# A change to a kernel

A Trainium2 kernel in Tile. Each change is traced through the code before it is run; then its result is given, and at the end why.

## The inputs

From the reference program:

~~~python
D_MODEL = 2048
BATCH = 1
SEQ = 512
DEPTH = 1
DN_HEADS = D_MODEL // 256
DN_HEAD_DIM = 128
DN_DIM = DN_HEADS * DN_HEAD_DIM
CONV_WIDTH = 4
CHUNK = 64
DF_HEADS = D_MODEL // 512
DF_HEAD_DIM = 128
DF_DIM = DF_HEADS * 2 * DF_HEAD_DIM
Q_BLOCK = 128
NUM_BUCKETS = 32
MAX_DISTANCE = 128
D_FF = 4 * D_MODEL
IN_COLS = 4 * DN_DIM + 2 * DN_HEADS + 3 * DF_DIM
MIX_WIDTH = DN_DIM + DF_DIM
kernel_name = "hybrid_gdn_diffattn_block"
_drawn_inputs = setup_inputs
def setup_inputs(seed: int = 0) -> dict:
    key = jax.random.key(seed)
    ks = jax.random.split(key, 20)
    f32 = jnp.float32
    nrm = lambda k, shape, s: jax.random.normal(k, shape, f32) * s
    x = jax.random.normal(ks[0], (BATCH, SEQ, D_MODEL), f32)
    attn_norm = 1.0 + nrm(ks[1], (DEPTH, D_MODEL), 0.02)
    w_in = nrm(ks[2], (DEPTH, D_MODEL, IN_COLS), D_MODEL ** -0.5)
    conv_w = nrm(ks[3], (DEPTH, CONV_WIDTH, 3 * DN_DIM), CONV_WIDTH ** -0.5)
    a_log = jnp.log(jax.random.uniform(ks[4], (DEPTH, DN_HEADS), f32, 1.0, 16.0))
    dt = jnp.exp(jax.random.uniform(ks[5], (DEPTH, DN_HEADS), f32, math.log(1e-3), math.log(1e-1)))
    dt_bias = dt + jnp.log(-jnp.expm1(-dt))
    dn_norm = 1.0 + nrm(ks[6], (DEPTH, DN_HEAD_DIM), 0.02)
    lambda_q1 = nrm(ks[7], (DEPTH, DF_HEAD_DIM), 0.1)
    lambda_k1 = nrm(ks[8], (DEPTH, DF_HEAD_DIM), 0.1)
    lambda_q2 = nrm(ks[9], (DEPTH, DF_HEAD_DIM), 0.1)
    lambda_k2 = nrm(ks[10], (DEPTH, DF_HEAD_DIM), 0.1)
    df_norm = 1.0 + nrm(ks[11], (DEPTH, 2 * DF_HEAD_DIM), 0.02)
    rel_bias = nrm(ks[12], (NUM_BUCKETS, DF_HEADS), 0.2)
    w_o = nrm(ks[13], (DEPTH, MIX_WIDTH, D_MODEL), MIX_WIDTH ** -0.5)
    mlp_norm = 1.0 + nrm(ks[14], (DEPTH, D_MODEL), 0.02)
    w_up = nrm(ks[15], (DEPTH, D_MODEL, D_FF), D_MODEL ** -0.5)
    w_down = nrm(ks[16], (DEPTH, D_FF, D_MODEL), D_FF ** -0.5)
    final_norm = 1.0 + nrm(ks[17], (D_MODEL,), 0.02)
    return {"x": x, "attn_norm": attn_norm, "w_in": w_in, "conv_w": conv_w,
            "a_log": a_log, "dt_bias": dt_bias, "dn_norm": dn_norm,
            "lambda_q1": lambda_q1, "lambda_k1": lambda_k1,
            "lambda_q2": lambda_q2, "lambda_k2": lambda_k2, "df_norm": df_norm,
            "rel_bias": rel_bias, "w_o": w_o, "mlp_norm": mlp_norm,
            "w_up": w_up, "w_down": w_down, "final_norm": final_norm}
def setup_inputs(seed=0):
    import zlib
    import numpy as np
    out = dict(_drawn_inputs(seed))
    spreads = {}
    factors = {'dn_norm': 7.644,
     'lambda_k1': 3.53,
     'lambda_q2': 3.444,
     'df_norm': 5.601,
     'mlp_norm': 3.393,
     'final_norm': 2.819}
    for name, (base, spread) in spreads.items():
        noise = np.random.default_rng([zlib.crc32(name.encode()), seed]).standard_normal(out[name].shape)
        drawn = base * np.exp(spread * noise) if base else spread * noise
        out[name] = __import__('jax').numpy.asarray(drawn.astype(out[name].dtype))
    for name, factor in factors.items():
        out[name] = (out[name] * factor).astype(out[name].dtype)
    return out
~~~

## The kernel

This version passes the check below. Parts that the changes do not touch are left out, as marked.

~~~python
import math
from contextlib import ExitStack, nullcontext
from itertools import chain
import numpy as np
import concourse.bass as bass
import concourse.tile as tile
from concourse import mybir
from concourse._compat import with_exitstack
from concourse.masks import make_identity
F32 = mybir.dt.float32
F32R = mybir.dt.float32r
AF = mybir.ActivationFunctionType
ALU = mybir.AluOpType
AX = mybir.AxisListType.X
P = 128
S = 512
NT = S // P
D = 2048
KD = D // P
NH = 8
NF = 4
DFF = 8192
NB = 32
NEG = -1.0e30
# ... lines 25 to 31 stand in the diff
    mp = ctx.enter_context(tc.tile_pool(name="mp", bufs=1))
    bp = ctx.enter_context(tc.tile_pool(name="bp", bufs=1))
    dp = ctx.enter_context(tc.tile_pool(name="dp", bufs=1, space=bass.MemoryType.DRAM))
    ps = ctx.enter_context(tc.tile_pool(name="ps", bufs=1, space=bass.MemoryType.PSUM))
    BUFS = {"p": 10, "x": 2, "w": 8, "m": 2, "u": 16, "raw": 9, "hi": 3, "lo": 3}
    uid = [0]
    def big(tag, shape, dt=F32, nm=None):
        uid[0] += 1
        return bp.tile(shape, dt, tag=tag, bufs=BUFS[tag], name=f"{nm or tag}_{uid[0]}")
    def small(n, nm="sm", dt=F32):
        uid[0] += 1
        return mp.tile([P, n], dt, tag=f"small{n}", bufs=8, name=f"{nm}_{uid[0]}")
    def acc():
        uid[0] += 1
        return ps.tile([P, 512], F32, tag="acc", bufs=4, name=f"acc_{uid[0]}")
    def bank():
        uid[0] += 1
        return ps.tile([P, 512], F32, tag="s", bufs=4, name=f"s_{uid[0]}")
    sps = bank
    def flat(t):
# ... lines 52 to 77 stand in the diff
    G.memset(ones, 1.0)
    upper = cp.tile([P, P], F32, name="upper")
    G.affine_select(upper, ones, [[1, P]], ALU.is_ge, 0.0, base=0, channel_multiplier=-1)
    slow = cp.tile([P, P], F32, name="slow")
    G.affine_select(slow, ones, [[-1, P]], ALU.is_gt, 0.0, base=0, channel_multiplier=1)
    flip = cp.tile([P, P], F32, name="flip")
# ... lines 84 to 103 stand in the diff
    V.tensor_scalar(g_df, vec[:, 33:35], 1.0 - lam_init, None, op0=ALU.mult)
    alb = cp.tile([P, 16], F32, name="alb")
    A.dma_start(out=alb[:, 0:8], in_=bass.AP(a_log.tensor, a_log.offset, [[0, P], [1, 8]]))
    A.dma_start(out=alb[:, 8:16], in_=bass.AP(dt_bias.tensor, dt_bias.offset, [[0, P], [1, 8]]))
    ea = cp.tile([P, 8], F32, name="ea")
    A.activation(ea, alb[:, 0:8], AF.Exp)
    lp = cp.tile([P, 2], F32, name="lp")
    V.tensor_mul(lp[:, 0:1], vec[:, 35:36], vec[:, 36:37])
    V.tensor_mul(lp[:, 1:2], vec[:, 37:38], vec[:, 38:39])
    plam = sps()
    T.matmul(plam[:, 0:2], lhsT=ones, rhs=lp, start=True, stop=True)
    le = cp.tile([P, 2], F32, name="le")
    A.activation(le, plam[:, 0:2], AF.Exp)
    lam = cp.tile([P, 1], F32, name="lam")
    V.scalar_tensor_tensor(lam, le[:, 0:1], lam_init, le[:, 1:2], op0=ALU.add, op1=ALU.subtract)
    def behind(name):
        return tc.issue_after(floor[name].ins) if name in floor else nullcontext()
    def rsqrt(dst, src, n, scale, eps):
        t = small(n, "rs")
        r = V.tensor_scalar(t, src, scale, eps, op0=ALU.mult, op1=ALU.add)
        G.tensor_tensor(dst, t, mhalf[:, 0:n], op=ALU.pow)
        return r
    def load_w(src, shape, chain=True, tag="raw"):
        raw = big(tag, [P, int(np.prod(shape[1:]))])
        with tc.issue_after(last_load[0].ins) if last_load[0] else nullcontext():
            d = nc.sync.dma_start(out=raw.rearrange("p (k n) -> p k n", k=shape[1]), in_=src)
        if chain:
            last_load[0] = d
        return raw
    last_load = [None]
    def parts(raw, k, tags=("hi", "lo")):
        n = raw.shape[1]
        hi, lo = (big(t, [P, n], F32R) for t in tags)
        with behind("square"):
            A.activation(hi, raw, AF.Copy)
        with behind("mean"):
            floor["lo"] = V.tensor_sub(lo, raw, hi.bitcast(F32))
        return tuple(z.rearrange("p (k n) -> p k n", k=k) for z in (hi, lo))
    def split(src, shape, tags=("hi", "lo"), tag="raw"):
        return parts(load_w(src, shape, tag=tag), shape[1], tags)
    def split_rows(psrc, scale):
        u = big("u", [P, 2, 512], F32R)
        hi, lo = u[:, 0, :], u[:, 1, :]
# ... lines 147 to 153 left out
    def to_feature_major(rows, rstd, scales):
        r = []
        for q in range(4):
            rq = []
            for t in range(NT):
                if t % 2 == 0:
                    z = big("p" if q == 3 else "w", [P, 2, 512], nm="un")
                if t % 2:
                    with behind("square" if q else "sum"):
                        A.activation(z[:, t % 2, :], rows[t][q], AF.Copy, scale=rstd[t])
                else:
                    with behind("mean" if q else "add"):
                        V.tensor_scalar(z[:, t % 2, :], rows[t][q], rstd[t], None, op0=ALU.mult)
                rq.append(z[:, t % 2, :])
            for k in range(4 * q, 4 * q + 4):
                pt = bank()
                for t in range(NT):
                    T.transpose(pt[:, t * P:(t + 1) * P], rq[t][:, (k % 4) * P:(k % 4 + 1) * P], ident)
                r.append(split_rows(pt, scales[:, k:k + 1]))
        return r
    def rms_cols(ss, n, eps):
        tot = small(n, "tot")
        V.tensor_reduce(tot, ss.rearrange("p (n q) -> p n q", n=n), axis=AX, op=ALU.add)
        rs = small(n, "rstd")
        floor["last mean"] = rsqrt(rs, tot, n, 1.0 / D, eps)
        return rs
    def cols_steps(po, w, col, act, parts_=1, tag="raw"):
        for u in range(2):
            hi, lo = split(w[u * 1024:(u + 1) * 1024, col:col + P].rearrange("(k p) n -> p k n", p=P), [P, 8, P], tag=tag)
# ... lines 183 to 190 left out
    def rows_steps(po, w, col, n, act, ks=range(KD), by_token=0, done=None, ready=()):
        per = max(j for j in range(1, 1024 // n + 1) if len(ks) % j == 0)
        held = []
        def three(t, k, bh, bl):
            ah, al = act(k) if callable(act) else act[k]
            o = po[t][:, 0:n]
            st = slice(t * P, (t + 1) * P)
            T.matmul(o, lhsT=ah[:, st], rhs=bh, start=k == 0, stop=False)
            T.matmul(o, lhsT=ah[:, st], rhs=bl, start=False, stop=False)
            T.matmul(o, lhsT=al[:, st], rhs=bh, start=False, stop=k == KD - 1)
        for u in range(0, len(ks), per):
            r0 = ks[u] * P
            if callable(act):
                act(ks[u])
            if u // per < len(ready):
                hi, lo = ready[u // per]
            else:
                hi, lo = split(w[r0:r0 + per * P, col:col + n].rearrange("(k p) n -> p k n", p=P), [P, per, n])
            for j in range(per):
                k = ks[u + j]
                if u + j >= len(ks) - by_token:
                    held.append((k, hi[:, j, :], lo[:, j, :]))
                    continue
                for t in range(NT):
                    three(t, k, hi[:, j, :], lo[:, j, :])
                yield
        if held:
            for t in range(NT):
                for k, bh, bl in held:
                    three(t, k, bh, bl)
                done(t)
                yield
    def run(g, n=None):
        for i, _ in enumerate(g):
            if n is not None and i + 1 >= n:
                return
# ... lines 227 to 230 left out
    def staggered(*streams):
        live, step = list(streams), 0
        while live:
            for e in list(live):
                if step >= e[0] and next(e[1], live) is live:
                    live.remove(e)
            step += 1
# ... lines 238 to 246 stand in the diff
    ab = cp.tile([P, NT, 16], F32, name="ab")
# ... lines 248 to 263 stand in the diff
    beta = cp.tile([P, NH, NT], F32, name="beta")
    gg = cp.tile([P, NH, NT], F32, name="gg")
    bv = ab[:, :, 0:8].rearrange("p t h -> p h t")
    av = ab[:, :, 8:16].rearrange("p t h -> p h t")
# ... lines 268 to 271 left out
    A.activation(e1, bv, AF.Exp, scale=-1.0)
    V.tensor_scalar(e1, e1, 1.0, None, op0=ALU.add)
    V.reciprocal(beta, e1)
    xa = s32("xa")
    V.tensor_tensor(xa, av, alb[:, 8:16].unsqueeze(2).to_broadcast([P, NH, NT]), op=ALU.add)
    ex = s32("ex")
    A.activation(ex, xa, AF.Abs)
    A.activation(ex, ex, AF.Exp, scale=-1.0)
    dd = s32("dd")
    V.tensor_scalar(dd, ex, 2.0, None, op0=ALU.add)
    V.reciprocal(dd, dd)
    V.tensor_mul(ex, ex, dd)
    s2 = s32("s2")
# ... lines 285 to 289 left out
    V.scalar_tensor_tensor(dd, ex, 2.0, dd, op0=ALU.mult, op1=ALU.mult)
    V.tensor_scalar(xa, xa, 0.0, None, op0=ALU.max)
# ... lines 292 to 297 left out
    for i, m in enumerate((upper, slow, ones)):
        pg = sps()
# ... lines 300 to 303 left out
    pg = sps()
    T.transpose(pg[0:NS, 0:P], gc, ident)
    gcT = cp.tile([NS, P], F32, name="gcT")
    V.tensor_copy(gcT, pg[0:NS, 0:P])
    nc.sync.dma_start(out=gcscr, in_=gcT)
    rb = cp.tile([P, NF], F32, name="rb")
    G.memset(rb, 0.0)
    G.memset(rb[32:33, :], NEG)
    A.dma_start(out=rb[0:NB, :], in_=rel_bias)
    oh = big("m", [P, 383], nm="oh")
# ... lines 314 to 330 stand in the diff
    def bc(col, n=P):
        return col.unsqueeze(2).to_broadcast([P, NT, n])
    def b4(nm, tag="w"):
        return big(tag, [P, 8, P], nm=nm)
    def half(i):
        return slice(4 * i, 4 * i + 4)
    def delta_proj(b, st):
        st.update(b=b, heads=(2 * b, 2 * b + 1), kq=[])
        for i, hd in enumerate(st["heads"]):
            for a, off in ((0, 1024), (1, 0), (2, 2048)):
                po = acc()
                yield from cols_steps(po, W, off + hd * P, uT, 2)
                if a == 0:
                    st["kq"].append(b4("kq", "p").rearrange("p (c a) s -> p c a s", a=2))
                if a == 2 and i == 0:
                    st["vT"] = b4("vT", "p")
                dst = st["vT"][:, half(i), :] if a == 2 else st["kq"][i][:, :, a, :]
                conv_silu(po, (8, 0, 16)[a] + hd, dst)
    def delta_tail(st):
# ... lines 350 to 375 left out
        kn, qn = rn[:, 0:8], rn[:, 8:16]
# ... lines 377 to 413 left out
        X = work[:, 0, :].rearrange("p (r s) -> p r s", r=8)
# ... lines 415 to 425 left out
        st.update(dm=dm, pT=pT, kdec=kdec, tscr=tscr, nbe=nbe, qn=qn)
        yield
    def delta_scan(st):
        heads, kq, vb, dm, pT, kdec, tscr, nbe, qn = (st[k] for k in ("heads", "kq", "vT", "dm", "pT", "kdec", "tscr", "nbe", "qn"))
# ... lines 430 to 437 left out
        R = b4("R")
        yield
        R = b4("R")
        for i in range(2):
            pr = sps()
# ... lines 443 to 451 left out
        for i in range(2):
            pr = sps()
# ... lines 454 to 462 left out
        t1, R2 = t0, R
        for i in range(2):
            pt1 = sps()
            for c in range(NT):
                T.transpose(pt1[0:64, c * 64:(c + 1) * 64], ut[0:64, 4 * i + c, 0:64], ident[0:64, 0:64])
            A.activation(t1[0:64, half(i), 0:64], pt1[0:64, 0:256].rearrange("p (c s) -> p c s", c=NT), AF.Copy)
            pr = sps()
            for c in range(NT):
                T.matmul(pr[0:64, c * 64:(c + 1) * 64], lhsT=dm[:, 4 * i + c, 0:64], rhs=ut[:, 4 * i + c, 64:128], start=True, stop=True)
            A.activation(R2[0:64, half(i), 0:64], pr[0:64, 0:256].rearrange("p (c s) -> p c s", c=NT), AF.Copy)
        yield
        for i in range(2):
            pr = sps()
            for c in range(NT):
                T.matmul(pr[0:64, c * 64:(c + 1) * 64], lhsT=t1[0:64, 4 * i + c, 0:64], rhs=R2[0:64, 4 * i + c, 0:64], start=True, stop=True)
            A.activation(ut[0:64, half(i), 64:128], pr[0:64, 0:256].rearrange("p (c s) -> p c s", c=NT), AF.Copy, scale=-1.0)
        o = t0
        yield
# ... lines 481 to 486 stand in the diff
                z = big("w", [P, 1024], nm="z")
                nc.sync.dma_start(out=z, in_=szscr[st["b"]])
                z = z.rearrange("p (a t s) -> p a t s", a=2, t=NT)
# ... lines 490 to 493 left out
            else:
                p = sps()
# ... lines 496 to 500 left out
                for i, hd in enumerate(heads):
                    n = 4 * i + c
                    V.scalar_tensor_tensor(rr[i], p1[i], nbe[:, n:n + 1], vb[:, n, :], op0=ALU.mult, op1=ALU.add)
# ... lines 504 to 512 left out
            p5, p4 = ([p[:, (2 * a + i) * P:(2 * a + i + 1) * P] for i in range(2)] for a in range(2))
# ... lines 514 to 518 left out
            for i, hd in enumerate(heads):
                n = 4 * i + c
                if c == 0:
                    A.activation(S1[i], p5[i], AF.Copy)
                    A.activation(o[:, n, :], p4[i], AF.Copy)
                else:
                    if c < NT - 1:
                        V.scalar_tensor_tensor(S1[i], state[i], dec[:, 2, hd, c:c + 1], p5[i], op0=ALU.mult, op1=ALU.add)
                    V.tensor_add(o[:, n, :], p4[i], o[:, n, :])
                A.activation(junk[i], o[:, n, :], AF.Square, accum_out=oss[:, n:n + 1])
            state = S1
            yield
        fac = small(8, "fac")
        V.tensor_mul(fac, q2, oss)
        rsqrt(fac, fac, 8, 1.0 / P, 1e-6)
        for i in range(2):
# ... lines 535 to 541 stand in the diff
        yield
        yt = ut.rearrange("p (i c) s -> p i (c s)", i=2)
        for i in range(2):
            py = sps()
            for c in range(NT):
                T.transpose(py[:, c * P:(c + 1) * P], o[:, 4 * i + c, :], ident)
            A.activation(yt[:, i, :], py, AF.Identity, scale=g_dn)
        nc.sync.dma_start(out=yscr[st["b"]], in_=flat(yt))
        yield
    def attn_cols(hd, st):
        for a, c0 in (("k", C_DK), ("q", C_DQ)):
            for m in range(2):
                po = acc()
# ... lines 555 to 561 stand in the diff
        for t in range(NT):
            if t % 2 == 0:
# ... lines 564 to 571 stand in the diff
        qT, kT = st["q"], st["k"]
        on = big("w", [P, NT, 256], nm="on")
        blk = [{} for _ in range(NT)]
        ready = []
        def logits(i):
            nk = (i + 1) * P
            far = max(nk - 256, 0)
            bs = bias[:, hd, 256 - (nk - far):256]
            ee, sm = big("w", [P, 2, 512], nm="e"), []
            for m in range(2):
                pl = sps()
                T.matmul(pl[:, 0:nk], lhsT=qT[:, m, i * P:(i + 1) * P], rhs=kT[:, m, 0:nk], start=True, stop=True)
                e = ee[:, m, :]
                V.tensor_add(e[:, far:nk], pl[:, far:nk], bs)
                if far:
                    A.activation(e[:, 0:far], pl[:, 0:far], AF.Copy)
                nm = small(1, "nm")
# ... lines 589 to 609 left out
        def values(i):
# ... lines 611 to 621 left out
            ss = small(1, "ss1")
# ... lines 623 to 672 left out
    def pair_of(src, tag):
        z = big(tag, [P, 2, 2, 256], F32R, nm="op")
        A.activation(z[:, 0], src, AF.Copy)
        V.tensor_sub(z[:, 1], src, z[:, 0].bitcast(F32))
        return z
    fscr = {}
# ... lines 679 to 705 stand in the diff
    def four_steps(b, left):
        for j in range(2):
            for i in range(2):
                keep(b, f"a{i + 1}{j + 1}", left[j][:, i])
                yield
    def recall(b, name):
        z = big("w" if name in ("a12", "a22") else "u", [P, 2, 2, 256], F32R, nm="fac")
# ... lines 713 to 718 stand in the diff
            for k in range(2):
                for t in range(2):
                    st = slice(t * P, (t + 1) * P)
                    head, tail = first and n == 0 and k == 0, last_ and n == len(facs) - 1 and k == 1
                    T.matmul(bank[t], lhsT=ah[:, k, st], rhs=bh[:, k, :], start=head, stop=False, skip_group_check=True)
# ... lines 724 to 733 stand in the diff
            return f[name]
        def add(bank, half, cg, op=ALU.add):
            for t in range(2):
                dst = rows[2 * half + t][cg]
                if op == ALU.add:
# ... lines 739 to 788 stand in the diff
        if k not in mixT:
            k0 = k - k % 2
            if k0 == KD - 2:
                yt = last_y[0]
            else:
                yt = load_w(yscr[k0 // 2].rearrange("p (k n) -> p k n", k=2), [P, 2, 512]).rearrange("p (k n) -> p k n", k=2)
            for i in range(2):
                mixT[k0 + i] = split_rows(yt[:, i, :], None)
        return mixT[k]
    h = [[None] * 4 for _ in range(NT)]
    ss = small(16, "ss")
    def residual(cgp, po):
        xr = [load_w(x[0, 2 * i * P:2 * (i + 1) * P, cgp * 512:(cgp + 1) * 512].rearrange("(t p) n -> p t n", p=P), [P, 2, 512])
# ... lines 802 to 809 left out
    po = [[acc() for _ in range(NT)]]
    weave(rows_steps(po[0], w_o[0], 0, 512, mix, range(KD - 2)), att)
    run(att)
    po.append([bank() for _ in range(NT)])
# ... lines 814 to 816 left out
        one = residual(c, po[c])
        for t in range(NT):
            one(t)
    po = [acc() for _ in range(NT)]
    run(rows_steps(po, w_o[0], 2 * 512, 512, mix))
    one = residual(2, po)
    for t in range(NT):
        one(t)
    po = [bank() for _ in range(NT)]
    one = residual(3, po)
# ... lines 827 to 831 left out
    NBLK = DFF // 512
# ... lines 833 to 836 left out
    hscr = [dp.tile([P, 2, 512], F32, name=f"hscr_{i}") for i in range(8)]
    uh, uf = [], [[], []]
    for q in range(4):
        rq = []
        for t in range(NT):
            if t % 2 == 0:
                z = big("w", [P, 2, 512], nm="un")
            if t % 2:
                with behind("square" if q else "sum"):
                    A.activation(z[:, t % 2, :], h[t][q], AF.Copy, scale=rstd[t])
            else:
                with behind("mean" if q else "add"):
                    V.tensor_scalar(z[:, t % 2, :], h[t][q], rstd[t], None, op0=ALU.mult)
            rq.append(z[:, t % 2, :])
        for k in range(4 * q, 4 * q + 4):
            pt = bank()
            for t in range(NT):
                T.transpose(pt[:, t * P:(t + 1) * P], rq[t][:, (k % 4) * P:(k % 4 + 1) * P], ident)
            z = big("u", [P, 2, 2, 256], F32R, nm="uh")
            pv, sc = pt.rearrange("p (i s) -> p i s", i=2), g_mlp[:, k:k + 1]
# ... lines 857 to 869 stand in the diff
        po = [acc() for _ in range(4)]
        for u in range(KD // 2):
            hi, lo = up_unit(u) if u else first
            for j in range(2):
                k = 2 * u + j
                ah, al = uh[k][:, :, 0, :], uh[k][:, :, 1, :]
                for c in range(4):
                    st = slice(c * P, (c + 1) * P)
                    T.matmul(po[c], lhsT=hi[:, j, st], rhs=ah, start=k == 0, stop=False)
                    T.matmul(po[c], lhsT=hi[:, j, st], rhs=al, start=False, stop=False)
                    T.matmul(po[c], lhsT=lo[:, j, st], rhs=ah, start=False, stop=k == KD - 1)
        floor.clear()
        run(u_factors())
        left = []
        for j in range(2):
            z = half_tile()
            for k in range(2):
                r = big("m", [P, 512], nm="relu")
                A.activation(r, po[2 * j + k], AF.Relu)
                A.activation(z[:, :, k, :], r.rearrange("p (i s) -> p i s", i=2), AF.Square)
            left.append(z)
        return left
    fu = {n: [None] * 8 for n in ("a11", "a12", "a22", "s1", "s2", "s3", "s4")}
    def u_factors():
        for q in range(4):
            xa, xb = uf[0][q], uf[1][q]
            a11, a21, a12, a22 = xa[:, :, 0, :], xa[:, :, 1, :], xb[:, :, 0, :], xb[:, :, 1, :]
            z = big("m", [P, 2, 2, 256], nm="s12")
            s1, s2 = z[:, 0], z[:, 1]
            def put(n, src, tag):
                o = big(tag, [P, 2, 2, 256], F32R, nm="u" + n)
                A.activation(o[:, :, 0, :], src, AF.Copy)
# ... lines 902 to 914 stand in the diff
                o = uh[k][:, 1]
                A.activation(o[:, 0, :], a21[:, i, :], AF.Copy)
                V.tensor_sub(o[:, 1, :], a21[:, i, :], o[:, 0, :].bitcast(F32))
                fu["s3"][k] = o
            yield
    def up_product(bank, name, wts, first, last_):
        for n, raw in enumerate(wts):
            bh, bl = parts(raw, 4)
            for j in range(4):
                k = 4 * n + j
                ah, al = fu[name][k][:, 0, :], fu[name][k][:, 1, :]
                for c in range(2):
                    dst, st = bank[:, c * 256:(c + 1) * 256], slice(c * P, (c + 1) * P)
                    head, tail = first and k == 0 and c == 0, last_ and k == 7
                    T.matmul(dst, lhsT=bh[:, j, st], rhs=ah, start=head, stop=False, skip_group_check=True)
# ... lines 930 to 991 stand in the diff
        fac, nxt = seven_steps(b - 1, left), []
        for _ in up_steps(b, nxt):
            next(fac, None)
        run(fac)
        left = nxt
    last_fac = four_steps(NBLK - 1, left)
    hb = []
    for i in range(8):
        z = big("p", [P, 2, 512], nm="hb")
        hb.append(z)
    h = [[hb[2 * cg + t // 2][:, t % 2, :] for cg in range(4)] for t in range(NT)]
# ... lines 1003 to 1010 stand in the diff
            down = block_steps(g, f, p, w_down[0], h)
            if g is groups[0]:
                rows_back((p, p + 2))
            if g is groups[-1] and p == 1:
                break
            for _ in down:
                next(last_fac, None)
    fac = []
# ... lines 1019 to 1025 stand in the diff
                        fac.extend([[recall(NBLK - 1, f"a{i + 1}{j + 1}") for i in range(2)] for j in range(2)])
                    r0 = 512 * (NBLK - 1) + 256 * j
                    wts[cg, j] = split(w_down[0, r0:r0 + 256, cg * 512:(cg + 1) * 512].rearrange("(k p) n -> p k n", p=P),
                                       [P, 2, 512], ("x", "x") if cg == 3 and j else ("u", "u"))
                bh, bl = wts[cg, j]
                ah, al = fac[j][t // 2]
                st = slice((t % 2) * P, (t % 2 + 1) * P)
                for k in range(2):
                    T.matmul(po, lhsT=ah[:, k, st], rhs=bh[:, k, :], start=j == 0 and k == 0, stop=False)
                    T.matmul(po, lhsT=ah[:, k, st], rhs=bl[:, k, :], start=False, stop=False)
                    T.matmul(po, lhsT=al[:, k, st], rhs=bh[:, k, :], start=False, stop=j == 1 and k == 1)
            V.tensor_add(h[t][cg], po, h[t][cg])
# ... lines 1038 to 1050 left out
    for t in range(NT):
        run(steps[t])
        ss = small(4, "ss")
# ... lines 1054 to 1058 left out
        for q in range(4):
# ... lines 1060 to 1063 left out
            else:
                A.activation(h[t][q], h[t][q], AF.Copy, scale=rs)
            nc.sync.dma_start(out=out[0, t * P:(t + 1) * P, q * 512:(q + 1) * 512], in_=h[t][q])
def _onehot():
    import math as m
    oh = np.zeros((128, 383), np.float32)
    for t in range(383):
        rel = 255 - t
        if rel < 0:
            oh[32, t] = 1.0
            continue
        b = rel if rel < 16 else min(31, 16 + int(m.log(rel / 16) / m.log(8) * 16))
        oh[b, t] += 1.0
        oh[31, t] -= 1.0
    return oh
_INS = ['x', 'attn_norm', 'w_in', 'conv_w', 'a_log', 'dt_bias', 'dn_norm', 'lambda_q1', 'lambda_k1',
        'lambda_q2', 'lambda_k2', 'df_norm', 'rel_bias', 'w_o', 'mlp_norm', 'w_up', 'w_down', 'final_norm']
def kernel(**inputs):
    import concourse.bacc as bacc
# ... lines 1083 to 1090 stand in the diff
    with tile.TileContext(nc) as tc:
        hybrid_block(tc, *args)
    r = run_bass_kernel_spmd(nc, [arrays], core_ids=[0])
    return r.results[0]["out_0_dram"]
~~~

## The check

Each version is built for the chip and then run in the instruction-level simulator with its race detector on. The run must end, and the outputs must be finite and agree with the reference within bounds. A version can fail by a data race, a semaphore race, a deadlock, NaN or inf, wrong values, a read of memory that it has not written, or a refusal by the build. The simulator fills memory that was never written with NaN and refuses most reads of bytes that still belong to an earlier tile. Tile gives a tile its slot at its first write; tiles of one tag take their slots in the order in which the code first writes them, while other ready work may be reordered; a deadlock over slots is found when the kernel is built. The race detector takes semaphore waits and drains, with what follows from them, as order. Queue order serves between TensorE's matmuls and transposes, except in the row-tile case below; on another engine it does not order a compute instruction's write after an earlier compute instruction's read, whatever the distance. It also counts as data races, when nothing orders them, two engines on one PSUM bank and 32-partition quadrant, reads included; two matmuls from different row tiles of one tiling mode into one bank and quadrant; and two Pool instructions in which different Q7 cores both read or both write the same 16 partitions, the cores being counted from each operand's start partition. A wait on an engine's compute instruction covers its earlier compute instructions. Most reads of SBUF or PSUM bytes last written under another tensor's name are refused, padding included.

## Change 1, to the kernel above

~~~diff
--- before.py
+++ after.py
@@ -25,7 +25,7 @@
 @with_exitstack
 def hybrid_block(ctx: ExitStack, tc: tile.TileContext, x, attn_norm, w_in, conv_w, a_log, dt_bias,
                  dn_norm, lq1, lk1, lq2, lk2, df_norm, rel_bias, w_o, mlp_norm, w_up, w_down,
-                 final_norm, onehot, out):
+                 final_norm, onehot, xt, cols, out):
     nc = tc.nc
     V, A, G, T = nc.vector, nc.scalar, nc.gpsimd, nc.tensor
     cp = ctx.enter_context(tc.tile_pool(name="cp", bufs=1))
@@ -52,26 +52,13 @@
         return t.rearrange("p c s -> p (c s)")
     def quad(t):
         return t.rearrange("p (c s) -> p c s", c=NT)
-    xt = []
-    for t in range(NT):
-        row = []
-        for i in range(2):
-            z = big("p", [P, 2, 512], nm="x")
-            nc.sync.dma_start(out=flat(z), in_=x[0, t * P:(t + 1) * P, i * 1024:(i + 1) * 1024])
-            row += [z[:, 0, :], z[:, 1, :]]
-        xt.append(row)
     def sumsq(src, col, on_act):
         junk = big("m", [P, 512], nm="junk")
         if on_act:
             return A.activation(junk, src, AF.Square, accum_out=col)
         else:
             return V.scalar_tensor_tensor(junk, src, 1.0, src, op0=ALU.mult, op1=ALU.mult, accum_out=col)
-    xss = []
     floor = {}
-    for t in range(NT):
-        xss.append(small(4, "ss"))
-        for q in range(4):
-            floor["mean" if q % 2 else "square"] = sumsq(xt[t][q], xss[t][:, q:q + 1], q % 2 == 0)
     ident = cp.tile([P, P], F32, name="ident")
     make_identity(nc, ident)
     ones = cp.tile([P, P], F32, name="ones")
@@ -84,20 +71,10 @@
     G.affine_select(flip, ones, [[1, P]], ALU.is_equal, 0.0, base=-(P - 1), channel_multiplier=1)
     mhalf = cp.tile([P, 16], F32, name="mhalf")
     G.memset(mhalf, -0.5)
-    vrow = cp.tile([39, P], F32, name="vrow")
-    for a, n, src in ((0, 16, attn_norm), (16, 16, mlp_norm), (32, 1, dn_norm), (33, 2, df_norm),
-                      (35, 1, lq1), (36, 1, lk1), (37, 1, lq2), (38, 1, lk2)):
-        A.dma_start(out=vrow[a:a + n, :], in_=src.rearrange("o (k p) -> (o k) p", p=P))
-    crow = cp.tile([96, P], F32, name="crow")
-    A.dma_start(out=crow, in_=conv_w[0].rearrange("j (k p) -> (j k) p", p=P))
-    pv = sps()
-    T.transpose(pv[:, 0:39], vrow, ident[:39, :39])
-    vec = cp.tile([P, 39], F32, name="vec")
-    V.tensor_copy(vec, pv[:, 0:39])
-    pc = sps()
-    T.transpose(pc[:, 0:96], crow, ident[:96, :96])
+    vec = cp.tile([P, 135], F32, name="vec")
+    nc.sync.dma_start(out=vec, in_=cols)
     cw = cp.tile([P, 96], F32, name="cw")
-    V.tensor_scalar(cw, pc[:, 0:96], 0.5, None, op0=ALU.mult)
+    V.tensor_scalar(cw, vec[:, 39:135], 0.5, None, op0=ALU.mult)
     g_attn, g_mlp, g_dn = vec[:, 0:16], vec[:, 16:32], vec[:, 32:33]
     g_df = cp.tile([P, 2], F32, name="g_df")
     lam_init = 0.8 - 0.6 * math.exp(-0.3 * 0)
@@ -238,9 +215,48 @@
             yield
     W = w_in[0]
     C_Z, C_DQ, C_DK, C_DV = 3072, 4112, 5136, 6160
-    first_z = [split(W[u * 256:(u + 1) * 256, C_Z:C_Z + 384].rearrange("(k p) n -> p k n", p=P), [P, 2, 384]) for u in range(2)]
-    uT = to_feature_major(xt, [rms_cols(ss, 1, 1e-6) for ss in xss], g_attn)
-    floor.clear()
+    xraw, uT, first_z = [], [], []
+    for u in range(KD // 2):
+        xraw.append(load_w(xt[u * 256:(u + 1) * 256, :].rearrange("(k p) n -> p k n", p=P), [P, 2, 512], tag="w"))
+        if u < 2:
+            first_z.append(load_w(W[u * 256:(u + 1) * 256, C_Z:C_Z + 384].rearrange("(k p) n -> p k n", p=P), [P, 2, 384]))
+    def scaled_rows(src, scale):
+        u = big("u", [P, 2, 512], F32R)
+        hi, lo = u[:, 0, :], u[:, 1, :]
+        A.activation(hi, src, AF.Identity, scale=scale)
+        V.scalar_tensor_tensor(lo, src, scale, hi.bitcast(F32), op0=ALU.mult, op1=ALU.subtract)
+        return hi, lo
+    def u_of(k):
+        if k not in u_made:
+            k0 = k - k % 2
+            for i in range(2):
+                u_made[k0 + i] = scaled_rows(xraw[k0 // 2][:, i * 512:(i + 1) * 512], g_attn[:, k0 + i:k0 + i + 1])
+            if k0 == 0:
+                first_z[:] = [parts(z, 2) for z in first_z]
+        return u_made[k]
+    u_made = {}
+    rsx = cp.tile([P, 2, NT], F32, name="rsx")
+    rsh = cp.tile([P, NT], F32, name="rsh")
+    rrow = cp.tile([P, 512], F32, name="rrow")
+    def row_norms():
+        for t in range(NT):
+            ss = small(4, "ss")
+            for i in range(2):
+                z = load_w(x[0, t * P:(t + 1) * P, i * 1024:(i + 1) * 1024].rearrange("p (k n) -> p k n", k=2), [P, 2, 512], tag="p")
+                for j in range(2):
+                    q = 2 * i + j
+                    sumsq(z[:, j * 512:(j + 1) * 512], ss[:, q:q + 1], q % 2 == 0)
+            tot = small(1, "tot")
+            V.tensor_reduce(tot, ss, axis=AX, op=ALU.add)
+            rsqrt(rsx[:, 0, t:t + 1], tot, 1, 1.0 / D, 1e-6)
+        V.tensor_copy(rsx[:, 1, :], rsx[:, 0, :])
+        V.tensor_scalar(rsh, rsx[:, 0, :], 0.5, None, op0=ALU.mult)
+        dg = big("m", [P, 512], nm="diag")
+        for t in range(NT):
+            V.tensor_scalar(dg[:, t * P:(t + 1) * P], ident, rsx[:, 0, t:t + 1], None, op0=ALU.mult)
+        pr = sps()
+        T.matmul(pr, lhsT=ones, rhs=dg, start=True, stop=True)
+        V.tensor_copy(rrow, pr)
     szscr = [dp.tile([P, 1024], F32, name=f"szscr_{i}") for i in range(NH // 2)]
     yscr = [dp.tile([P, 1024], F32, name=f"yscr_{i}") for i in range(KD // 2)]
     sz = [big("w", [P, 2, NT, P], nm="sz") for _ in range(4)]
@@ -248,16 +264,19 @@
     for lo_h, nh in ((0, 3), (3, 3), (6, 2)):
         n = nh * P + (16 if lo_h == 6 else 0)
         po = [bank() if lo_h == 3 else acc() for _ in range(NT)]
-        run(rows_steps(po, W, C_Z + lo_h * P, n, uT, ready=() if lo_h else first_z))
+        run(rows_steps(po, W, C_Z + lo_h * P, n, u_of if lo_h == 0 else uT, ready=() if lo_h else first_z))
+        if lo_h == 0:
+            uT += [u_made[k] for k in range(KD)]
+            row_norms()
         for t in range(NT):
             th = big("w", [P, nh * P], nm="th")
-            A.activation(th, po[t][:, 0:nh * P], AF.Tanh, scale=0.5)
+            A.activation(th, po[t][:, 0:nh * P], AF.Tanh, scale=rsh[:, t:t + 1])
             for i in range(nh):
                 hd = lo_h + i
                 V.scalar_tensor_tensor(sz[hd // 2][:, hd % 2, t, :], th[:, i * P:(i + 1) * P], 1.0,
                                        po[t][:, i * P:(i + 1) * P], op0=ALU.add, op1=ALU.mult)
             if lo_h == 6:
-                V.tensor_copy(ab[:, t, :], po[t][:, nh * P:nh * P + 16])
+                V.tensor_scalar(ab[:, t, :], po[t][:, nh * P:nh * P + 16], rsx[:, 0, t:t + 1], None, op0=ALU.mult)
     for i in range(4):
         nc.sync.dma_start(out=szscr[i], in_=sz[i].rearrange("p a t s -> p (a t s)"))
     NS = NH * NT
@@ -314,17 +333,18 @@
     A.dma_start(out=oh, in_=onehot)
     prb = sps()
     T.matmul(prb[:NF, :383], lhsT=rb, rhs=oh, start=True, stop=True)
-    rrow = big("m", [NF, 383], nm="rrow")
-    V.tensor_copy(rrow, prb[:NF, :383])
+    brow = big("m", [NF, 383], nm="brow")
+    V.tensor_copy(brow, prb[:NF, :383])
     rscr = dp.tile([NF, 383], F32, name="rscr")
-    A.dma_start(out=rscr, in_=rrow)
+    A.dma_start(out=rscr, in_=brow)
     def conv_silu(po, tile_i, dst):
         z = big("x", [P, 2, 512], nm="cv")
         c, th = z[:, 0, :], z[:, 1, :]
-        A.activation(c, po, AF.Identity, scale=cw[:, 72 + tile_i:73 + tile_i])
+        V.tensor_mul(th, po, rrow)
+        A.activation(c, th, AF.Identity, scale=cw[:, 72 + tile_i:73 + tile_i])
         for sft in (1, 2, 3):
             j = 3 - sft
-            V.scalar_tensor_tensor(c[:, sft:], po[:, 0:512 - sft], cw[:, 24 * j + tile_i:24 * j + tile_i + 1],
+            V.scalar_tensor_tensor(c[:, sft:], th[:, 0:512 - sft], cw[:, 24 * j + tile_i:24 * j + tile_i + 1],
                                    c[:, sft:], op0=ALU.mult, op1=ALU.add)
         A.activation(th, c, AF.Tanh)
         V.scalar_tensor_tensor(dst, quad(th), 1.0, quad(c), op0=ALU.add, op1=ALU.mult)
@@ -481,6 +501,8 @@
         oss, q2 = small(8, "oss"), small(8, "q2")
         V.tensor_mul(q2, qn, qn)
         V.tensor_scalar(q2, q2, 1.0 / P, None, op0=ALU.mult)
+        qr = small(8, "qr")
+        V.tensor_mul(qr, qn, rsx.rearrange("p a t -> p (a t)"))
         state = [None, None]
         for c in range(NT):
             if c == NT - 1:
@@ -535,7 +557,7 @@
             V.tensor_mul(o[:, half(i), :], o[:, half(i), :], z[:, i])
         yield
         with behind("lo"):
-            V.scalar_tensor_tensor(fac, fac, 0.5 * P ** -0.5, qn, op0=ALU.mult, op1=ALU.mult)
+            V.scalar_tensor_tensor(fac, fac, 0.5 * P ** -0.5, qr, op0=ALU.mult, op1=ALU.mult)
         for i in range(2):
             V.tensor_tensor(o[:, half(i), :], o[:, half(i), :], bc(fac[:, half(i)]), op=ALU.mult)
         yield
@@ -555,7 +577,7 @@
                 yield from cols_steps(po, W, c0 + (2 * hd + m) * P, uT, 2)
                 if m == 0:
                     st[a] = big("p", [P, 2, 512], nm="d" + a)
-                A.activation(st[a][:, m, :], po, AF.Copy, scale=1.0 if a == "k" else P ** -0.5)
+                V.scalar_tensor_tensor(st[a][:, m, :], po, 1.0 if a == "k" else P ** -0.5, rrow, op0=ALU.mult, op1=ALU.mult)
     def attn_values(pair, vt):
         po = [acc() for _ in range(NT)]
         yield from rows_steps(po, W, C_DV + pair * 512, 512, uT)
@@ -564,8 +586,8 @@
                 vh = big("p", [P, 2, 512], F32R, nm="dvh")
                 vl = big("p" if pair else "x", [P, 2, 512], F32R, nm="dvl")
             hi, lo = vh[:, t % 2, :], vl[:, t % 2, :]
-            A.activation(hi, po[t], AF.Copy)
-            V.tensor_sub(lo, po[t], hi.bitcast(F32))
+            A.activation(hi, po[t], AF.Identity, scale=rsx[:, 0, t:t + 1])
+            V.scalar_tensor_tensor(lo, po[t], rsx[:, 0, t:t + 1], hi.bitcast(F32), op0=ALU.mult, op1=ALU.subtract)
             vt.append((hi, lo))
     def attention(hd, st, vt, keep=None):
         voff = hd % 2 * 256
@@ -679,27 +701,29 @@
     def keep(b, name, src):
         z = pair_of(src, "w")
         fscr[b, name] = dp.tile([P, 1024], F32, name=f"f_{name}_{b}")
-        nc.sync.dma_start(out=fscr[b, name], in_=z.bitcast(F32).rearrange("p a k s -> p (a k s)"))
-    FACTORS = ("a11", "s1", "s2", "s4", "s3", "a12", "a22")
+        E = nc.sync if b < NBLK - 2 else G
+        E.dma_start(out=fscr[b, name], in_=z.bitcast(F32).rearrange("p a k s -> p (a k s)"))
+    def negated_less(out, a, b):
+        V.scalar_tensor_tensor(out, a, -1.0, b, op0=ALU.mult, op1=ALU.subtract)
     def seven_steps(b, left):
         a11, a21, a12, a22 = left[0][:, 0], left[0][:, 1], left[1][:, 0], left[1][:, 1]
         z = big("m", [P, 2, 2, 256], nm="s12")
         s1, s2 = z[:, 0], z[:, 1]
-        G.tensor_add(s1, a21, a22)
         keep(b, "a11", a11)
         yield
-        G.tensor_sub(s2, s1, a11)
+        keep(b, "a12", a12)
+        V.tensor_sub(s1, a21, a22)
+        yield
         keep(b, "s1", s1)
+        negated_less(s2, s1, a11)
         yield
         keep(b, "s2", s2)
         yield
-        G.tensor_sub(s1, a12, s2)
-        keep(b, "a12", a12)
-        yield
+        negated_less(s1, s2, a12)
         keep(b, "s4", s1)
         yield
-        G.tensor_sub(s2, a11, a21)
         keep(b, "a22", a22)
+        V.tensor_add(s2, a11, a21)
         yield
         keep(b, "s3", s2)
         yield
@@ -713,6 +737,12 @@
         with tc.issue_after(last_load[0].ins):
             last_load[0] = nc.sync.dma_start(out=z.bitcast(F32).rearrange("p a k s -> p (a k s)"), in_=fscr[b, name])
         return z[:, 0], z[:, 1]
+    def add_in(raws, srcs, k):
+        for z, src in zip(raws, srcs):
+            G.dma_start(out=z.rearrange("p (k n) -> p k n", k=k), in_=src.rearrange("(k p) n -> p k n", p=P), accum_op=ALU.add)
+    def sums(a, b):
+        for x1, x2 in zip(a, b):
+            V.tensor_add(x1, x1, x2)
     def product(bank, facs, wts, first, last_):
         for n, ((ah, al), raw) in enumerate(zip(facs, wts)):
             bh, bl = parts(raw, 2)
@@ -724,10 +754,11 @@
                     T.matmul(bank[t], lhsT=ah[:, k, st], rhs=bl[:, k, :], start=False, stop=False, skip_group_check=True)
                     T.matmul(bank[t], lhsT=al[:, k, st], rhs=bh[:, k, :], start=False, stop=tail, skip_group_check=True)
     def block_steps(bs, f, p, w, rows):
-        def quarter(i, j):
+        def srcs(i, j):
             c0 = 1024 * j + 512 * p
-            return [load_w(w[512 * b + 256 * i:512 * b + 256 * i + 256, c0:c0 + 512].rearrange("(k p) n -> p k n", p=P), [P, 2, 512])
-                    for b in bs]
+            return [w[512 * b + 256 * i:512 * b + 256 * i + 256, c0:c0 + 512] for b in bs]
+        def quarter(i, j, tags=("raw",) * 3):
+            return [load_w(z.rearrange("(k p) n -> p k n", p=P), [P, 2, 512], tag=t) for z, t in zip(srcs(i, j), tags)]
         def factor(name):
             if name not in f:
                 f[name] = [recall(b, name) for b in bs]
@@ -739,50 +770,44 @@
                     V.tensor_add(dst, bank[t], dst)
                 else:
                     V.tensor_sub(dst, dst, bank[t])
-        def diff(E, out, a, b):
-            for o, x1, x2 in zip(out, a, b):
-                E.tensor_sub(o, x1, x2)
+        t1 = quarter(0, 0)
         fa = factor("a11")
-        b11 = quarter(0, 0)
         X = [acc(), acc()]
-        product(X, fa, b11, True, False)
+        product(X, fa, t1, True, False)
+        add_in(t1, srcs(0, 1), 2)
         add(X, 0, p)
         yield
+        b21 = quarter(1, 0, ("x", "x", "m"))
+        fa = factor("a12")
+        Y = [bank(), bank()]
+        product(Y, fa, b21, True, True)
+        add(Y, 0, p)
+        yield
         fa = factor("s1")
-        b12 = quarter(0, 1)
-        t1 = b11
-        diff(V, t1, b12, b11)
         Z = [acc(), acc()]
         product(Z, fa, t1, True, False)
         add(Z, 1, p + 2)
         yield
+        t3 = quarter(1, 1)
         fa = factor("s2")
-        b22 = quarter(1, 1)
-        t2 = t1
-        diff(V, t2, b22, t1)
-        product(X, fa, t2, False, False)
-        add(X, 0, p + 2)
-        yield
-        product(Z, factor("s4"), b22, False, True)
-        add(Z, 0, p + 2)
-        yield
-        t3 = b12
-        diff(G, t3, b22, b12)
-        product(X, factor("s3"), t3, False, True)
-        add(X, 1, p)
+        sums(t1, t3)
+        product(X, fa, t1, False, False)
+        add(X, 0, p + 2, ALU.subtract)
+        yield
+        product(Z, factor("s4"), t3, False, True)
+        add_in(t3, srcs(0, 1), 2)
+        add(Z, 0, p + 2, ALU.subtract)
+        yield
+        fa = factor("s3")
+        product(X, fa, t3, False, True)
+        add(X, 1, p, ALU.subtract)
         add(X, 1, p + 2)
         yield
-        fa = factor("a12")
-        b21 = quarter(1, 0)
+        fa = factor("a22")
+        sums(t1, b21)
         Y = [bank(), bank()]
-        product(Y, fa, b21, True, True)
-        add(Y, 0, p)
-        yield
-        t4 = b21
-        diff(G, t4, t2, b21)
-        Y = [bank(), bank()]
-        product(Y, factor("a22"), t4, True, True)
-        add(Y, 1, p, ALU.subtract)
+        product(Y, fa, t1, True, True)
+        add(Y, 1, p)
         yield
     mixT = {}
     def mix(k):
@@ -857,13 +882,12 @@
             A.activation(z[:, :, 0, :], pv, AF.Identity, scale=sc)
             V.scalar_tensor_tensor(z[:, :, 1, :], pv, sc, z[:, :, 0, :].bitcast(F32), op0=ALU.mult, op1=ALU.subtract)
             uh.append(z)
+            if k % 2 == 0:
+                uf[k // 8].append(big("w", [P, 2, 2, 256], nm="uf"))
+            A.activation(uf[k // 8][k % 8 // 2][:, k % 2], pv, AF.Identity, scale=sc)
     for cg in range(4):
         for t in range(NT):
-            nc.sync.dma_start(out=hscr[2 * cg + t // 2][:, t % 2, :], in_=h[t][cg])
-    for k in range(KD):
-        if k % 2 == 0:
-            uf[k // 8].append(big("w", [P, 2, 2, 256], nm="uf"))
-        G.tensor_tensor(uf[k // 8][k % 8 // 2][:, k % 2], uh[k][:, :, 0, :].bitcast(F32), uh[k][:, :, 1, :].bitcast(F32), op=ALU.add)
+            G.dma_start(out=hscr[2 * cg + t // 2][:, t % 2, :], in_=h[t][cg])
     def half_tile():
         return big("w", [P, 2, 2, 256], nm="hf")
     def up_first():
@@ -902,13 +926,13 @@
                 V.tensor_sub(o[:, :, 1, :], src, o[:, :, 0, :].bitcast(F32))
                 for i in range(2):
                     fu[n][2 * q + i] = o[:, i]
-            V.tensor_add(s1, a21, a22)
+            V.tensor_sub(s1, a21, a22)
             put("s1", s1, "p")
-            V.tensor_sub(s2, s1, a11)
+            negated_less(s2, s1, a11)
             put("s2", s2, "p")
-            V.tensor_sub(s1, a12, s2)
+            negated_less(s1, s2, a12)
             put("s4", s1, "x" if q < 2 else "p")
-            V.tensor_sub(a21, a11, a21)
+            V.tensor_add(a21, a11, a21)
             for i in range(2):
                 k = 2 * q + i
                 fu["a11"][k], fu["a12"][k], fu["a22"][k] = uh[k][:, 0], uh[8 + k][:, 0], uh[8 + k][:, 1]
@@ -930,62 +954,55 @@
                     T.matmul(dst, lhsT=bh[:, j, st], rhs=al, start=False, stop=False, skip_group_check=True)
                     T.matmul(dst, lhsT=bl[:, j, st], rhs=ah, start=False, stop=tail, skip_group_check=True)
     def up_steps(b, left):
+        def srcs(i, j):
+            c0 = 512 * b + 256 * j
+            return [w_up[0, 1024 * i + 512 * n:1024 * i + 512 * n + 512, c0:c0 + 256] for n in range(2)]
         def quarter(i, j):
-            c0 = 512 * b + 256 * j
-            return [load_w(w_up[0, 1024 * i + 512 * n:1024 * i + 512 * n + 512, c0:c0 + 256].rearrange("(k p) n -> p k n", p=P), [P, 4, 256])
-                    for n in range(2)]
-        def diff(out, a, b):
-            for o, x1, x2 in zip(out, a, b):
-                V.tensor_sub(o, x1, x2)
-        def squared_relu(dst):
-            A.activation(dst, dst, AF.Relu)
+            return [load_w(z.rearrange("(k p) n -> p k n", p=P), [P, 4, 256]) for z in srcs(i, j)]
+        def squared_relu(dst, sign=1.0):
+            A.activation(dst, dst, AF.Relu, scale=sign)
             A.activation(dst, dst, AF.Square)
         flat2 = lambda z: z.rearrange("p k s -> p (k s)")
         left += [half_tile(), half_tile()]
         c11, c21, c12, c22 = (flat2(left[j][:, i]) for j in range(2) for i in range(2))
         e1, e2 = (big("w", [P, 2, 512], nm="e") for _ in range(2))
         x1, p5, u2, u3 = e1[:, 0, :], e1[:, 1, :], e2[:, 0, :], e2[:, 1, :]
-        b11 = quarter(0, 0)
-        bA = bank()
-        up_product(bA, "a11", b11, True, False)
-        A.activation(x1, bA, AF.Copy)
-        yield
-        b12 = quarter(0, 1)
-        t1 = b11
-        diff(t1, b12, b11)
-        bC = bank()
-        up_product(bC, "s1", t1, True, False)
-        A.activation(p5, bC, AF.Copy)
-        yield
-        b22 = quarter(1, 1)
-        t2 = t1
-        diff(t2, b22, t1)
-        bB = acc()
-        up_product(bB, "s2", t2, True, False)
-        V.tensor_add(u2, bB, x1)
+        t1 = quarter(0, 0)
+        X = acc()
+        up_product(X, "a11", t1, True, False)
+        add_in(t1, srcs(0, 1), 4)
+        A.activation(x1, X, AF.Copy)
         yield
         b21 = quarter(1, 0)
-        up_product(bA, "a12", b21, False, True)
-        A.activation(c11, bA, AF.Relu)
-        A.activation(c11, c11, AF.Square)
-        yield
-        t4 = b21
-        diff(t4, t2, b21)
-        bD = acc()
-        up_product(bD, "a22", t4, True, True)
-        yield
-        up_product(bC, "s4", b22, False, True)
-        V.tensor_add(c12, bC, u2)
-        squared_relu(c12)
-        yield
-        t3 = b12
-        diff(t3, b22, b12)
-        up_product(bB, "s3", t3, False, True)
-        V.tensor_add(u3, bB, x1)
-        V.tensor_sub(c21, u3, bD)
+        Y = bank()
+        up_product(Y, "a12", b21, True, True)
+        V.tensor_add(c11, Y, x1)
+        squared_relu(c11)
+        yield
+        Z = acc()
+        up_product(Z, "s1", t1, True, False)
+        A.activation(p5, Z, AF.Copy)
+        yield
+        t3 = quarter(1, 1)
+        sums(t1, t3)
+        up_product(X, "s2", t1, False, False)
+        A.activation(u2, X, AF.Copy)
+        yield
+        up_product(Z, "s4", t3, False, True)
+        add_in(t3, srcs(0, 1), 4)
+        V.tensor_add(c12, Z, u2)
+        squared_relu(c12, -1.0)
+        yield
+        up_product(X, "s3", t3, False, True)
+        A.activation(u3, X, AF.Copy)
+        V.tensor_add(c22, X, p5)
+        squared_relu(c22)
+        yield
+        sums(t1, b21)
+        Y = bank()
+        up_product(Y, "a22", t1, True, True)
+        V.tensor_sub(c21, Y, u3)
         squared_relu(c21)
-        G.tensor_add(c22, u3, p5)
-        squared_relu(c22)
         yield
     left = up_first()
     for b in range(1, NBLK):
@@ -1003,8 +1020,9 @@
     def rows_back(cgs):
         for cg in cgs:
             for i in range(2):
-                nc.sync.dma_start(out=hb[2 * cg + i], in_=hscr[2 * cg + i])
-    groups = [[b, b + 1] for b in range(0, NBLK - 2, 2)] + [[NBLK - 2]]
+                with tc.issue_after(last_load[0].ins):
+                    last_load[0] = nc.sync.dma_start(out=hb[2 * cg + i], in_=hscr[2 * cg + i])
+    groups = [[0]] + [[b, b + 1, b + 2] for b in range(1, NBLK - 3, 3)] + [[NBLK - 3, NBLK - 2]]
     for g in groups:
         f = {}
         for p in range(2):
@@ -1019,7 +1037,7 @@
     wts = {}
     def plain_steps(t):
         for cg in range(4):
-            po = acc() if cg % 2 else bank()
+            po = bank()
             for j in range(2):
                 if (cg, j) not in wts:
                     if not fac:
@@ -1083,8 +1101,17 @@
     from concourse.bass_utils import run_bass_kernel_spmd
     nc = bacc.Bacc("TRN2", target_bir_lowering=False, num_devices=1, dynamic_dma_scratch_size=1024)
     arrays, args = {}, []
-    for name in _INS + ["onehot"]:
-        a = _onehot() if name == "onehot" else np.ascontiguousarray(inputs[name])
+    for name in _INS + ["onehot", "xt", "cols"]:
+        if name == "onehot":
+            a = _onehot()
+        elif name == "xt":
+            a = np.ascontiguousarray(inputs["x"][0].T)
+        elif name == "cols":
+            rows = [inputs[n].reshape(-1, 128) for n in ("attn_norm", "mlp_norm", "dn_norm", "df_norm", "lambda_q1", "lambda_k1",
+                                                         "lambda_q2", "lambda_k2", "conv_w")]
+            a = np.ascontiguousarray(np.concatenate(rows).T)
+        else:
+            a = np.ascontiguousarray(inputs[name])
         arrays[f"in_{name}_dram"] = a
         args.append(nc.dram_tensor(f"in_{name}_dram", a.shape, mybir.dt.from_np(a.dtype), kind="ExternalInput").ap())
     args.append(nc.dram_tensor("out_0_dram", (1, S, D), F32, kind="ExternalOutput").ap())
~~~

### Trace

1. The diff in order.
- Signature, host arrays: adds `xt` (2048×512) and `cols` (128×135).
- Setup: drops the early x loads, `xss`, `vrow`, `crow` and two transposes; `vec` grows to 135 columns.
- Input norm: `xraw` (8 "w"), `u_of` (16 "u"), `row_norms` ("p", "m", one "s" bank), new `rsx`, `rsh`, `rrow`.
- `th`, `ab`, conv, scan, q/k and v take the row norm late.
- `keep`/`seven_steps`: new signs; the last stores go on G.
- `add_in`: accumulating G DMAs into "raw" tiles; `sums`: V adds in place.
- `block_steps`, `up_steps`, `u_factors`: new Strassen schedule; b21 goes in "x","x","m".
- `uf` ("w") is written inside the transpose loop; `hscr` stores move to G; `rows_back` is chained; groups of up to three; `po = bank()`.

2. Host arguments. The loop appends `_INS`, onehot, xt, cols, then out; the signature ends `onehot, xt, cols, out`. Rows of `cols`: 16+16+1+2+4 = 39, then 4·3072/128 = 96, total 135. `vec[:, 39:135]` is conv_w in (j k) order, and `24 * j + tile_i` still indexes it. Closed.

3. First product. `u_of` is passed while `uT` is empty, but at lo_h = 0 the act is callable, so `act(k) if callable(act)` serves. n = 384 gives per = 2. `act(0)` makes u 0 and 1, then `first_z[:] = [...]` replaces the contents of the same list passed as `ready`, before `len(ready)` is tested. At u = 2 `ready[1]` serves; at u = 4 `split` does. The last trip, u = 14, makes 14 and 15. `uT += [...]` then fills the list that later closures hold. "u" needs 16 of 16. The eight `xraw` take all of "w", and `th` and `sz` are first written after those are read. "hi"/"lo" hold two of three. No cycle.

4. Row norm. `dg` holds diag(rs) per 128 tokens; ones times `dg` gives `rrow[m, 128t+s]` = rs of token 128t+s. Columns 0..511 fill one bank. `rsx[:, 1, :]` is copied before `rsx.rearrange("p a t -> p (a t)")` is read, and its order 4a+t matches `n = 4 * i + c`.
SiLU: tanh(0.5·rs·po) uses `rsh`; (tanh+1)·po lacks one rs, which `qr` supplies in `fac`. `ab`, conv, q, k and v each receive rs once. In `conv_silu`, `th` is read by the three taps before Tanh overwrites it; that hazard runs between V and A and Tile adds the wait. Closed.

5. Legality. `V.tensor_mul(th, po, rrow)` and the q/k operation have one PSUM input. The new PSUM readers are V and A; G gets no PSUM operand. The Trainium skill ties accumulate during DMA to the software path, and `add_in` is issued on G with float32 on both sides.

6. Does the algebra hold? s1 = a21−a22, s2 = −s1−a11, s4 = −s2−a12, s3 = a11+a21. The right sides: t1 = b11+b12, then +b22, then +b21; t3 = b22, then b22+b12.
P1+P6 = (a22−a21)(b11+b12+b22) − a11(b12+b22).
Adding P5+P7 leaves −a11·b12 − a12·b22, and both parts are subtracted from (0, p+2): right.
P1+P6+P3+P5 = a21·b12 + a22·b22, added to (1, p+2): right.
P4 − (P1+P6+P3) = a21·b11 + a22·b21 at (1, p): right.
In `up_steps`, c12 = −(Z+u2) through `scale=sign` with −1, c22 = X+p5, c21 = Y−u3: right. `u_factors` and `seven_steps` use the same signs, and each s1/s2 overwrite follows the read of the old value. Closed.

7. Is the accumulate ordered? The skill warns that an access landing between an accumulate's read and write is lost unless the earlier DMA is awaited. For t1: sync load, `parts` reads, `add_in`, `parts` reads, then `sums`. All name the same tile, so Tile orders load before accumulate and accumulate before reader. For t3: `sums(t1, t3)` and the s4 `parts` precede its `add_in`. Each destination element is named once. No race.

8. PSUM accumulation. The X bank gets `head` only in the a11 product. The skill says the first flag clears bits for the whole bank, so the c = 1 columns overwrite with clear bits; s2 and s3 then add. The hardware allows mid-group reads when synchronised, these matmuls all carry `skip_group_check=True`, and Tile serialises the bank. X and Z take four "acc" in `block_steps`, Y two "s".

9. Slots around `uf`. "w" has 8. At q = 3: uf0..5 and two `un` make 8. `uf6` must wait for an `un`, released by the transposes of k = 15. Does that need `uf6`? pt of k = 12 stays held, but 13, 14 and 15 take the other three of four "s" banks. Their transposes need no "w" slot, so the `un` tiles free and uf6, uf7 follow. At q = 2 the count is 4+2+2 = 8, also enough. This is exact, and closes provided no other "w" tile is held; the home of `h` is in left-out lines.

10. Slots in the groups. Groups are [0], [1..3], [4..6], [7..9], [10..12], [13,14]. Three blocks hold 15 "u" and 6 "w"; t1 and t3 hold 6 of 9 "raw"; b21 takes 2 "x", 1 "m". While `last_fac` runs, the group is [0]: two recalled "w", two of `left`, one or two of `keep`. All four keeps end within its seven steps. Up steps: left 2+2, e 2, keep 2 = 8 "w".

11. Tail. The last group holds 10 "u" while `plain_steps` wants 14 for weights and 2 for factors. The p = 1 factors are already recalled, so their release needs only down products on X and Z. The weights using "x" wait for `sums(t1, b21)`, which needs no slot of theirs. Raw: t1 2, t3 2, waiting weights 4 = 8 of 9. The interleaving lines are left out; no cycle appears.

12. Space. The "bp" slots are 53×4 KiB = 217,088 B and do not grow. Growth in "cp": 384 + 32 + 32 + 2048 − 1024 = 1472 B. If the limit is 224 KiB less the 1 KiB scratch, 11,264 B remain for "cp" and "mp". Printed new "cp" is about 6.9 KB and the printed small tags about 1 KB. Where `bias` lives and its size are left out, so the total cannot be formed. The 1 KiB scratch also carries the SWDGE descriptors; the skill gives no bound that this decides.

13. Moved reads. `hscr` is written by G and read by sync through one DRAM tile, so Tile waits. `rows_back` joins the load chain after loads already issued; its "p" slots free with the up products before it. In the first product `behind("square")` finds no "square" in `floor` and becomes a null context.

14. Weighing. No certain fault was found. The riskiest new access is the accumulate into t1, closed by shared-tile tracking; next is the `uf6` wait, closed by four banks. Space and hidden slot holders remain as residual risk. The forecast is a pass.

Verdict before the run: it passes the check (chance of passing: 70 in 100).

### Result

The version was refused by the build.

~~~text
ValueError: This dma_start needs 65 read and 33 write descriptors per DMA engine (16 in use): one per contiguous run of the last dimension (two reads per run, because it accumulates), plus one for the semaphore. On the nc.gpsimd queue each engine's descriptor ring holds 63 (dynamic_dma_scratch_size / 16 - 1). Split it into several dma_starts, or make the runs longer. Too many descriptors (out, then in_) for APs raw_1382_8461 and in_w_up_dram with shapes [128, 4, 256] and [128, 4, 256]; aps [[1024, 128], [256, 4], [1, 256]] and [[8192, 128], [1048576, 4], [1, 256]]
  Generated at kernel.py:742
  line 1118, in kernel: with tile.TileContext(nc) as tc:
~~~

## Trying a fix

The build refuses one accumulating DMA on the G queue: `add_in(t1, srcs(0, 1), 4)` in `up_steps`. A `[128, 4, 256]` tile spreads 128 partitions over 16 engines, so 8 partitions of 4 runs give 32 runs per engine. The source's runs of 256 columns are not adjacent in `w_up`. That makes 32 + 1 = 33 write descriptors and, with two reads per run, 64 + 1 = 65 reads, against a ring of 1024 / 16 - 1 = 63. The change's `G.dma_start(..., accum_op=ALU.add)` sets it off. The same shape comes again at `add_in(t3, srcs(0, 1), 4)`. Calls with `k` of 2 need only 33 reads and 17 writes. A repair must halve the runs per DMA; doing so inside `add_in` mends both calls and leaves the scratch size alone.

~~~diff
--- before.py
+++ after.py
@@ -740,5 +740,7 @@
     def add_in(raws, srcs, k):
         for z, src in zip(raws, srcs):
-            G.dma_start(out=z.rearrange("p (k n) -> p k n", k=k), in_=src.rearrange("(k p) n -> p k n", p=P), accum_op=ALU.add)
+            zk, sk = z.rearrange("p (k n) -> p k n", k=k), src.rearrange("(k p) n -> p k n", p=P)
+            for j in range(0, k, 2):
+                G.dma_start(out=zk[:, j:j + 2, :], in_=sk[:, j:j + 2, :], accum_op=ALU.add)
     def sums(a, b):
         for x1, x2 in zip(a, b):
~~~

Each accumulating DMA now covers two row groups: 16 runs per engine, 33 reads and 17 writes, both under 63. For `k` of 4 the two DMAs name disjoint halves of the tile, so neither can lose the other's addition, and Tile still orders both after the load and before the readers. No tile or slot is added. The risks are more DMAs passing through one small ring and a space, deadlock or race fault hidden by the early refusal. A pass is more likely. Chance of passing: 75 in 100.

The patched version passed the check.

The run confirms that the split in `add_in` ends the refusal and that no second fault was hidden; it was not run on a chip. The patch cures the fault for both calls in `up_steps` and keeps all of the change, at the price of two DMAs where one stood. "A repair must halve the runs per DMA" is too strong: three row groups in one DMA need 49 reads and also fit.

## Why change 1 failed

The rule comes from the message: the descriptors that one DMA on the Pool queue puts on an engine must fit that engine's ring, whose length follows from `dynamic_dma_scratch_size`. The same scratch size stands in the original passing kernel. It was harmless there because the printed loads and stores are issued from `nc.sync` and `A`, and nothing printed uses `accum_op`.

On a chip. The build refuses this version, so no program exists and nothing reaches a chip.

The trace in hindsight. Step 5 closed the legality of `add_in` on engine and dtype alone and counted no descriptors. Step 12 came closest: it noted that "The 1 KiB scratch also carries the SWDGE descriptors" but dropped the matter with "the skill gives no bound that this decides".

The exact limit and the two reads per run come from the message, but the pages held a warning. The Trainium skill's page "DMA: Bandwidth & Descriptors" gives 16-byte descriptors, one contiguous run of the last dimension per descriptor, and an accumulate that also reads its destination. With `dynamic_dma_scratch_size=1024` printed, an estimate of 64 entries against twice 32 reads and a semaphore descriptor was worth making, and would have marked the transfer as a risk.

Step 7 even used the accumulate's extra read, but only for ordering. The space that step 12 left open held: the patched version passed with the scratch size unchanged. Step 14 weighed the accumulate by its ordering alone and forecast a pass, which the build refuted.

To carry over. When a change adds or reshapes a DMA on the Pool queue, moves one there or makes one accumulate, count contiguous last-dimension runs per engine, double the reads if it accumulates, add one for the semaphore, and compare with `dynamic_dma_scratch_size / 16 - 1`.
